# A change to a kernel

A Trainium2 kernel in Tile. Each change is traced through the code before it is run; then its result is given, and at the end why.

## The inputs

From the reference program:

~~~python
D_MODEL = 1024
BATCH = 1
SEQ = 256
DEPTH = 2
DEC_BATCH = 8
DEC_SEQ = 1
PAST_LEN = 1024
PAGE_SIZE = 128
HEAD_DIM = 64
ATT_WIDTH = D_MODEL // 2
N_HEADS = ATT_WIDTH // HEAD_DIM
N_KV = 2
HG = N_HEADS // N_KV
CMP_BLOCK = 32
CMP_STRIDE = 16
CMP_HID = 128
SLC_BLOCK = 64
N_SEL = 16
WINDOW = 512
Q_BLOCK = 128
FORCE_BONUS = 1e6
SSM_INNER = D_MODEL - ATT_WIDTH
SSM_HEAD_DIM = 64
SSM_HEADS = SSM_INNER // SSM_HEAD_DIM
SSM_GROUPS = 2
D_STATE = 64
SSM_CONV = 4
SSM_CHUNK = 128
CONV_DIM = SSM_INNER + 2 * SSM_GROUPS * D_STATE
D_FF = 2816
FFN_CONV = 3
IN_DIM = ATT_WIDTH + 6 * N_KV * HEAD_DIM + 3 * N_HEADS + SSM_INNER + CONV_DIM + SSM_HEADS
EPS = 1e-6
NEG = -1e30
BIG_POS = 2 ** 30
SCALE = HEAD_DIM ** -0.5
kernel_name = 'nsa_mamba2_hymba_convffn_decode_step'
_first_inputs = setup_inputs
_narrow_inputs = setup_inputs
~~~

The reference program's inputs, by name, type and shape:

~~~text
x_prompt: float32 [1, 256, 1024]
x_sample: float32 [8, 1, 1024]
cache_cmp_k: float32 [2, 80, 128, 2, 64]
cache_cmp_v: float32 [2, 80, 128, 2, 64]
cache_slc_k: float32 [2, 80, 128, 2, 64]
cache_slc_v: float32 [2, 80, 128, 2, 64]
state_win_k: float32 [2, 8, 512, 2, 64]
state_win_v: float32 [2, 8, 512, 2, 64]
state_ssm: float32 [2, 8, 8, 64, 64]
state_ssm_conv: float32 [2, 8, 3, 768]
state_ffn_conv: float32 [2, 8, 2, 2816]
page_table: int32 [8, 8]
c_prompt: float32 [1, 1024]
c_sample: float32 [8, 1024]
ada_w: float32 [2, 1024, 6144]
ada_b: float32 [2, 6144]
norm1_g: float32 [2, 1024]
norm2_g: float32 [2, 1024]
w_in: float32 [2, 1024, 2592]
cmpk_w1: float32 [2, 32, 64, 128]
cmpk_b1: float32 [2, 128]
cmpk_w2: float32 [2, 128, 64]
cmpv_w1: float32 [2, 32, 64, 128]
cmpv_b1: float32 [2, 128]
cmpv_w2: float32 [2, 128, 64]
ssm_conv_w: float32 [2, 4, 768]
ssm_conv_b: float32 [2, 768]
dt_bias: float32 [2, 8]
a_log: float32 [2, 8]
d_skip: float32 [2, 8]
ssm_norm_g: float32 [2, 512]
w_out: float32 [2, 1024, 1024]
ffn_w_up: float32 [2, 1024, 5632]
ffn_conv_w: float32 [2, 3, 2816]
ffn_conv_b: float32 [2, 2816]
ffn_w_down: float32 [2, 2816, 1024]
final_g: float32 [1024]
~~~

## The kernel

This version passes the check below. Parts that the changes do not touch are left out, as marked.

~~~python
from contextlib import ExitStack
import numpy as np
import concourse.bass as bass
import concourse.tile as tile
from concourse import mybir
from concourse._compat import with_exitstack
F32 = mybir.dt.float32
F32R = mybir.dt.float32r
I32 = mybir.dt.int32
AF = mybir.ActivationFunctionType
OP = mybir.AluOpType
AX = mybir.AxisListType
ET = mybir.EngineType
NL = 2
D = 1024
TP = 256
NS = 8
T = TP + NS
KC = 8
NFF = 22
PAST = 1024
NPG = 8
NPOOL = 80
NCMP = 63
EPS = 1e-6
TINY = 1.1754943508222875e-38
GELU_C = 0.7978845608028654
CONST_W = {}
from itertools import chain
ADA_BUFS = {"cmp": 3, "att": 2, "ffn": 4}
def _const_array():
    parts = []
    def add(name, a):
        a = np.asarray(a, np.float32)
        b = np.zeros((128, a.shape[1]), np.float32)
        b[:a.shape[0]] = a
        CONST_W[name] = (sum(x.shape[1] for x in parts), b.shape[1])
        parts.append(b)
    i = np.arange(128)
    slopes = 2.0 ** -(np.arange(8) + 1.0)
# ... lines 41 to 46 left out
    slope = np.where(live, slopes[h], 0.0)
    add("ident", np.eye(128))
    add("one", np.ones((128, 1)))
    tri = (i[:, None] <= i[None, :])
    add("tri", tri)
# ... lines 52 to 83 left out
    add("sum4", np.tile(np.eye(32), (4, 1)))
    add("iota", np.broadcast_to(np.arange(16.0), (128, 16)))
    return np.concatenate(parts, 1)
CONSTS = _const_array()
@with_exitstack
def decode_step(ctx, tc, I, O):
# ... lines 90 to 92 left out
        def __init__(self, name, engine):
            self.name, self.engine = name, engine
        def __getattr__(self, op):
            f = getattr(self.engine, op)
            def emit(*a, **k):
                ins = f(*a, **k)
                if self.name in pinned:
                    tc.keep_in_program_order(ins)
                return ins
            return emit
    V, S, G, PE = [Pinned(*z) for z in (("DVE", nc.vector), ("ACT", nc.scalar), ("POOL", nc.gpsimd), ("PE", nc.tensor))]
    P = ctx.enter_context(tc.tile_pool(name="sb", bufs=1))
    PS = ctx.enter_context(tc.tile_pool(name="ps", bufs=1, space=bass.MemoryType.PSUM))
# ... lines 106 to 108 left out
    def begin(name):
        c = tc.tile_pool(name=name, bufs=1, reuse_waits="tile")
        pools.append(c.__enter__())
        pools_names.append(name)
        return c
    def end(c):
        pools.pop()
        pools_names.pop()
        c.__exit__(None, None, None)
    def sb(shape, tag, bufs=1, dt=F32, pool=None):
        uid[0] += 1
        return (pool or P).tile([128] + list(shape), dt, tag=tag, bufs=bufs, name=f"{tag}_{uid[0]}")
    def ps(tag, bufs):
        uid[0] += 1
        return PS.tile([128, 512], F32, tag=tag, bufs=bufs, name=f"ps{tag}_{uid[0]}")
    def at():
        return ps("at", BANKS[0])
    def mm():
        return ps("mm", BANKS[1])
    def sx():
        return ps("at", BANKS[0])
    def fl():
        return ps("fl", 1)
    def s1(n=288):
        return sb([n], "s1", 6)
    def ph(shape, tag, bufs=1, dt=F32):
        return sb(shape, tag, bufs, dt, pools[-1])
    def small(shape, bufs=1, tag=None):
        return sb(shape, tag, bufs, F32, pools[-1])
# ... lines 138 to 140 left out
    K = {n: cst[:, o:o + w] for n, (o, w) in CONST_W.items()}
    ident, ones = K["ident"], K["one"].to_broadcast([128, 128])
    pt = P.tile([1, NS * NPG], I32, name="pt", tag="pt")
    load(pt, I["pt"])
    cT = s1()[:, :256].rearrange("p (a b) -> p a b", a=KC)
    load(cT, I["cT"])
    x = sb([KC, T], "x")
    th = s1()[:, :256].rearrange("p (a b) -> p a b", a=KC)
    S.activation(th, cT, AF.Tanh, scale=0.5)
    V.scalar_tensor_tensor(th, th, 1.0, cT, op0=OP.add, op1=OP.mult)
    cs = sb([KC, 32], "cs")
    V.tensor_scalar(cs, th, 0.5, None, op0=OP.mult)
    qz = sb([NS, 32], "qz")
    G.memset(qz, 0.0)
    def split(src, hi, lo):
        S.activation(hi, src, AF.Copy)
        V.tensor_tensor(lo, src, hi.bitcast(F32), op=OP.subtract)
    def wsplit(src):
        hi = sb([KC, 128], "whi", WB[0], F32R)
        lo = sb([KC, 128], "wlo", WB[1], F32R)
        split(src, hi, lo)
        return hi, lo
    def gemm8(out, w, a, a0=0, first=True, last=True, n=KC):
        whi, wlo = w
        ahi, alo = a
        for k in range(n):
            PE.matmul(out, whi[:, k, :], ahi[:, a0 + k, :], start=first and k == 0, stop=False)
            PE.matmul(out, whi[:, k, :], alo[:, a0 + k, :], start=False, stop=False)
            PE.matmul(out, wlo[:, k, :], ahi[:, a0 + k, :], start=False, stop=last and k == n - 1)
    def together(calls):
        for n, (out, w, a, start, stop) in enumerate(calls):
            if n == 0:
                PE.matmul(out, w, a, start=start, stop=stop)
                continue
            with tc.high_priority():
                tc.keep_in_program_order(PE.matmul(out, w, a, start=start, stop=stop))
    def rsqrt(m, y, t, ti):
        V.tensor_scalar(ti.bitcast(I32), m.bitcast(I32), 1, None, op0=OP.logical_shift_right)
        V.tensor_scalar(y.bitcast(I32), ti.bitcast(I32), -1.0, float(0x5F3759DF), op0=OP.mult, op1=OP.add)
        for _ in range(3):
            V.tensor_tensor(t, y, y, op=OP.mult)
            V.scalar_tensor_tensor(t, t, -0.5, m, op0=OP.mult, op1=OP.mult)
            V.scalar_tensor_tensor(y, t, 1.5, y, op0=OP.add, op1=OP.mult)
    rows = sb([384], "row")
    G.memset(rows, 1.0)
    def inv_roots(acc, n, scale):
        V.tensor_copy(rows[:n, :T], acc)
        o = at()
        for c in range(3):
            PE.matmul(o[:, n * c:n * c + n], rows[:n, 128 * c:128 * c + 128], ident[:n, :n], start=True, stop=True)
        m, y, t, ti = [sb([6], f"rs{i}")[:, :3 * n] for i in range(4)]
        V.tensor_scalar(m, o[:, :3 * n], scale, EPS, op0=OP.mult, op1=OP.add)
        rsqrt(m, y, t, ti)
        out = []
        for i in range(n):
            o = mm()[:, :T]
            for c in range(3):
                w = min(128, T - 128 * c)
                PE.matmul(o[:, 128 * c:128 * c + w], y[:w, n * c + i:n * c + i + 1].to_broadcast([w, 128]), ident[:w, :w],
                          start=True, stop=True)
            out.append(o)
        return out
    SUMS = []
    def square(k):
        sq = s1()[:, :T]
        S.activation(sq, x[:, k, :], AF.Square)
        if k == 0:
            SUMS.append(rows[:, :T])
            G.tensor_copy(SUMS[-1], sq)
        elif k < KC - 1:
            G.tensor_tensor(SUMS[-1], SUMS[-1], sq, op=OP.add)
        else:
            acc = at()[:1, :T]
            PE.matmul(acc, K["one"], SUMS[-1], start=True, stop=False)
            PE.matmul(acc, K["one"], sq, start=False, stop=True)
            SUMS[-1] = acc
    def norm(a, sh, hi, lo):
        rs, = inv_roots(SUMS[-1], 1, 1.0 / D)
        ts = sb([KC, NS], "ts", 1)
        V.tensor_tensor(ts, x[:, :, TP:], a[:, :, 1:9], op=OP.mult)
        V.tensor_tensor(ts, ts, rs[:, TP:].unsqueeze(1).to_broadcast([128, KC, NS]), op=OP.mult)
        V.tensor_tensor(ts, ts, sh[:, :, 1:9], op=OP.add)
        S.activation(hi[:, :, TP:], ts, AF.Copy)
        V.tensor_tensor(lo[:, :, TP:], ts, hi[:, :, TP:].bitcast(F32), op=OP.subtract)
        for k in range(KC):
            t = s1()[:, :TP]
            V.scalar_tensor_tensor(t, x[:, k, :TP], a[:, k, 0:1], rs[:, :TP], op0=OP.mult, op1=OP.mult)
            S.activation(hi[:, k, :TP], t, AF.Identity, bias=sh[:, k, 0:1])
            V.scalar_tensor_tensor(lo[:, k, :TP], t, sh[:, k, 0:1], hi[:, k, :TP].bitcast(F32), op0=OP.add,
                                   op1=OP.subtract)
    def residual(m, out, gate):
        V.scalar_tensor_tensor(x[:, m, :TP], out[:, :TP], gate[:, m, 0:1], x[:, m, :TP], op0=OP.mult, op1=OP.add)
        t = sb([NS], "rt", 2)
        V.tensor_tensor(t, out[:, TP:T], gate[:, m, 1:9], op=OP.mult)
        V.tensor_tensor(x[:, m, TP:], x[:, m, TP:], t, op=OP.add)
    def wtile(src):
        t = sb([KC, 128], "st", WB[2])
        load(t, src)
        return t
    def load_pages(dst, src, s, a0, n, p0=0, pn=NPG):
        _, ids = nc.values_load_multi_w_load_instructions(
            pt[0:1, s * NPG + p0:s * NPG + p0 + pn], engines=[ET.SP], min_val=0, max_val=NPOOL - 1,
            skip_runtime_bounds_check_because="page ids of the pool")
        for i, v in enumerate(ids):
            load(dst[:, i], src[bass.ds(v, 1), :, a0:a0 + n, :].rearrange("o p a f -> (o p) a f"))
    MOD = {}
    def run(gen):
        for _ in gen:
            pass
    def ada(l, js, wide=0):
        if l not in MOD:
            MOD[l] = sb([48, 9], "mod", 2)
            b = sb([48], "adab", 2)
            load(b, I["adab"][l])
            MOD[l, "b"] = b
        for j in js:
            acc = fl()[:, :256]
            for kk in range(0, KC, 2):
                two = []
                if wide:
                    t = ph([2, 4, 256], "cpg", wide)
                    two = [(kk, t[:, 0]), (kk + 1, t[:, 1])]
                for k in (kk, kk + 1):
                    name = pools_names[-1]
                    if not wide:
                        t = sb([4, 256], "ada", ADA_BUFS[name[:3]], F32, pools[-2] if name == "attn1" else pools[-1])
                        two.append((k, t))
                    load(two[k - kk][1], I["ada"][l, j, k])
                together([(acc[32 * g:32 * g + 32, :], cs[:, k, :], t[:, g, :], k == 1, k == KC - 2)
                          for k, t in reversed(two) for g in range(4)])
                yield
            m = sb([256], "adam", 1)
            S.activation(m, acc, AF.Copy)
            tr = fl()
            for i in range(2):
                PE.transpose(tr[:, i * 128:(i + 1) * 128], m[:, i * 128:(i + 1) * 128], ident)
            V.tensor_tensor(MOD[l][:, 8 * j:8 * j + 8, :].rearrange("p (g i) m -> p g i m", g=4),
                            tr[:, :256].rearrange("p (i g m) -> p g i m", i=2, g=4)[:, :, :, 0:9],
                            MOD[l, "b"][:, 8 * j:8 * j + 8].rearrange("p (g i) -> p g i", g=4)
                            .unsqueeze(3).to_broadcast([128, 4, 2, 9]), op=OP.add)
    def gain(l, j, ng):
        a = sb([KC, 9], "gain", 2)
        V.scalar_tensor_tensor(a, MOD[l][:, 8 * j:8 * j + 8, :], 1.0, ng.unsqueeze(2).to_broadcast([128, KC, 9]),
                               op0=OP.add, op1=OP.mult)
        return a
    PAR = {}
    def params(l):
# ... lines 288 to 292 left out
        for name, shape in PAR_SHAPES:
            n = int(np.prod(shape))
            v = t[:, o:o + n]
            o += n
            p[name] = v if len(shape) == 1 else v.rearrange(
                {2: "p (a b) -> p a b", 3: "p (a b c) -> p a b c"}[len(shape)],
                **dict(zip("ab", shape[:-1])))
# ... lines 300 to 308 left out
    def gelu2(u, n):
        for a in range(0, n, 252):
            b = min(n, a + 252)
            t = s1()[:, :b - a]
            S.activation(t, u[:, a:b], AF.Square)
            V.tensor_scalar(t, t, 0.044715, 1.0, op0=OP.mult, op1=OP.add)
            V.tensor_tensor(t, t, u[:, a:b], op=OP.mult)
            S.activation(t, t, AF.Tanh, scale=GELU_C)
            V.scalar_tensor_tensor(u[:, a:b], t, 1.0, u[:, a:b], op0=OP.add, op1=OP.mult)
    CMP = {}
    def compress(l, both, bufs):
# ... lines 320 to 323 left out
        W = {}
        def weights(kv):
            whi = ph([16, 128], f"cwh{kv * both}", 1, F32R)
            wlo = ph([16, 128], f"cwl{kv * both}", 1, F32R)
            for ab in range(2):
                split(wtile(I["cw1"][l, kv, :, 8 * ab:8 * ab + 8, :]), whi[:, 8 * ab:8 * ab + 8, :],
                      wlo[:, 8 * ab:8 * ab + 8, :])
            W[kv] = (whi, wlo)
        def pages(s, kv, n):
            t = ph([NPG, 2 if both else 1, 128], "cpg", bufs)
            load_pages(t[:, :, :n], I["cmpc"][l], s, kv, n)
            return t
        def unit(kv, sp, raws):
# ... lines 337 to 340 left out
            for jh in range(2):
# ... lines 342 to 348 left out
                for j in range(4):
                    for ab in range(2):
                        jj = ab * 8 + jh * 4 + j
                        a0 = 2 * ab
                        for w, d in ((whi, chi), (whi, clo), (wlo, chi)):
                            PE.matmul(o, w[:, jj, :], d[:, j, :, a0:a0 + 126], start=first,
                                      stop=(jh == 1 and j == 3 and ab == 1 and w is wlo))
                            first = False
            hid = ph([2, 126], "hid", 2)
            S.activation(hid, o, AF.Identity, bias=p["cb1"][:, kv:kv + 1])
# ... lines 359 to 374 left out
        late = None
        order = [(kv, sp) for sp in range(4) for kv in range(2)] if both else [(kv, sp) for kv in range(2) for sp in range(4)]
        for kv, sp in order:
            if kv not in W:
                weights(kv)
            if not both:
                raws = [pages(s, kv, 1)[:, :, 0, :] for s in (2 * sp, 2 * sp + 1)]
            elif kv == 0:
                pair = [pages(s, 0, 2) for s in (2 * sp, 2 * sp + 1)]
            if both:
# ... lines 385 to 391 left out
    def mtile(src, h, out=None):
        out = mm() if out is None else out
        gemm8(out[:, :T], wsplit(wtile(src)), h)
        return out
    def layer(l, A, pa, early, done, side, fill):
        p = PAR[l]
        def pha(shape, tag, bufs=1, dt=F32):
            return sb(shape, tag, bufs, dt, A)
# ... lines 400 to 404 left out
        for _ in range(GAP[l]):
            next(side, None)
        pb = begin(f"attn{l}") if early is None else None
        def slot(tag, shape, dt=F32):
            return sb(shape, tag, dict(whi=WB[0], wlo=WB[1], st=WB[2])[tag], dt)
        order = (0, 2, 4, 6, 1, 3, 5, 7)
        ring = []
        def fetch():
# ... lines 413 to 417 left out
            if i == 2:
                load(t, I["wst"][l, s])
                store(O["wst"][l, s], t)
                v = t.rearrange("p (a c f) -> p a c f", a=2, c=4)
                ring.append((v[:, 0], v[:, 1]))
            else:
                v = t.rearrange("p (c a f) -> p c a f", a=2, c=4)
                load_pages(v, I["slcc"][l], s, 0, 2, 4 * i, 4)
                ring.append((v[:, :, 0, :], v[:, :, 1, :]))
        first = iter(()) if early is None else early()
        w = sb([KC, 32], "st", WB[2])
        load(w, I["wgd"][l])
        o = mm()
        for k4 in range(0, KC, 4):
            for n in range(2):
                for c in range(4):
                    PE.matmul(o[32 * c:32 * c + 32, :T], w[:, k4 + c, :], h[n][:, k4 + c, :].bitcast(F32),
                              start=k4 == 0 and n == 0, stop=k4 > 0 and n == 1)
        S.activation(rows[:, :T], o[:, :T], AF.Copy)
        gdp = at()
        gdv = gdp[:, :96].rearrange("p (t c) -> p t c", t=3)
        for t in range(3):
            PE.matmul(gdv[:, t, :], rows[:, t * 128:(t + 1) * 128], K["sum4"], start=True, stop=True)
        gates = pha([3, 24], "gates", 1)
        S.activation(gates, gdv[:, :, :24], AF.Exp, scale=-1.0)
        V.tensor_scalar(gates, gates, 1.0, None, op0=OP.add)
        V.reciprocal(gates, gates)
        dt = pha([3, 8], "dt", 1)
        V.tensor_tensor(dt, gdv[:, :, 24:32], p["dtb"].unsqueeze(1).to_broadcast([128, 3, 8]), op=OP.add)
        mx, sz, sy, sa = [pha([3, 8], f"sp{i}") for i in range(4)]
        V.tensor_scalar(mx, dt, 0.0, None, op0=OP.max)
        V.scalar_tensor_tensor(sz, mx, -2.0, dt, op0=OP.mult, op1=OP.add)
        S.activation(sz, sz, AF.Exp)
        V.tensor_scalar(sy, sz, 2.0, None, op0=OP.add)
        V.reciprocal(sy, sy)
        V.tensor_tensor(sz, sz, sy, op=OP.mult)
        V.tensor_tensor(sy, sz, sz, op=OP.mult)
# ... lines 455 to 457 left out
        V.scalar_tensor_tensor(sa, sa, 1.0, sz, op0=OP.add, op1=OP.mult)
        V.scalar_tensor_tensor(dt, sa, 2.0, mx, op0=OP.mult, op1=OP.add)
        ea = pha([8], "ea")
        S.activation(ea, p["alog"], AF.Exp)
        dta = pha([3, 8], "dta", 1)
        V.scalar_tensor_tensor(dta, dt, -1.0, ea.unsqueeze(1).to_broadcast([128, 3, 8]), op0=OP.mult, op1=OP.mult)
        cst_in = pha([6, 32], "cstin", 1)
        load(cst_in, I["convst"][l])
        cout = pha([6, 35], "cout", 1)
        xc = pha([6, 288], "xc", 1)
        for m in range(6):
# ... lines 469 to 481 left out
            for k in range(1, 4):
                V.scalar_tensor_tensor(a, r[:, k:k + 288], p["convh"][:, m, k:k + 1], a, op0=OP.mult, op1=OP.add)
            t = s1()
            S.activation(t, a, AF.Tanh)
            V.scalar_tensor_tensor(xc[:, m, :], t, 1.0, a, op0=OP.add, op1=OP.mult)
        store(O["conv"][l], cout)
        zz = pha([4, T], "zz", 1)
        def gating():
            for m in range(4):
                split(wtile(I["win"][l, 16 + m]), *spare)
                o = mm()
                gemm8(o[:, :T], spare, h, n=4, last=False)
                yield
                gemm8(o[:, :T], [z[:, 4:] for z in spare], h, 4, first=False, n=4)
                t = s1()[:, :T]
                S.activation(t, o[:, :T], AF.Tanh, scale=0.5)
                V.scalar_tensor_tensor(zz[:, m, :], t, 1.0, o[:, :T], op0=OP.add, op1=OP.mult)
                yield
            outs.append(sb([KC, T], "hhi", 1, F32R))
            outs.append(sb([KC, T], "hlo", 1, F32R))
        q = pha([4, T], "q", 1)
        kv = pha([6, T], "kv", 1)
        for m in list(range(4, 10)) + list(range(4)):
# ... lines 505 to 511 left out
            if m < 4:
                S.activation(q[:, m, :], o[:, :T], AF.Copy, scale=0.125)
            else:
                S.activation(kv[:, m - 4, :], o[:, :T], AF.Copy)
        store(O["kv"][l], kv)
        vt = pha([2, 2, 128], "vt", 1)
        vn = pha([2, 128], "vn", 1)
        for b, m in ((0, 3), (1, 5)):
            o = at()
            for t in range(2):
                PE.transpose(o[:, t * 128:(t + 1) * 128], kv[:, m, t * 128:(t + 1) * 128], ident)
            PE.transpose(o[:8, 256:384], kv[:, m, TP:], ident)
            S.activation(vt[:, b], o[:, :256].rearrange("p (t f) -> p t f", t=2), AF.Copy)
            S.activation(vn[:8, b], o[:8, 256:384], AF.Copy)
# ... lines 526 to 530 left out
        def samples():
# ... lines 532 to 574 left out
            V.tensor_copy(imp, imp_p[:, :16])
            V.tensor_reduce(st4[:, 4:5], imp[:, 1:15], axis=AX.X, op=OP.min)
            pen = small([16], 1, "pen")
            V.memset(pen, 0.0)
# ... lines 579 to 584 left out
            pct = sx()
            PE.transpose(pct[:NCMP, :128], pcg, ident)
            pcT = small([128], 1, "pg")
            S.activation(pcT[:NCMP], pct[:NCMP, :128], AF.Copy)
            yield
            def base(i, sc):
                G.iota(sc, pattern=[[1, 512]], base=(-1024, -512, -512)[i], channel_multiplier=0,
                       allow_small_or_imprecise_dtypes=True)
                if i == 2:
                    V.tensor_scalar(sc, sc, K["slope"], None, op0=OP.mult)
                    return
                v = sc.rearrange("p (b k) -> p b k", k=64)
                V.scalar_tensor_tensor(v, v, K["slope"], pen[:, 8 * i:8 * i + 8].unsqueeze(2).to_broadcast([128, 8, 64]),
                                       op0=OP.mult, op1=OP.add)
            def scores(i, sc):
                o = sx()
                for n, s in enumerate(order):
                    c = s // 2
                    PE.matmul(o[32 * c:32 * c + 32, :], qz[:, s, :], ring[NS * i + n][0], start=s % 2 == 0, stop=s % 2 == 1)
                V.tensor_tensor(sc, sc, o, op=OP.add)
            def transposed(sc, pT):
                o = mm()
                for j in range(4):
                    PE.transpose(o[:, j * 128:(j + 1) * 128], sc[:, j * 128:(j + 1) * 128], ident)
                S.activation(pT, o.rearrange("p (a b) -> p a b", a=4), AF.Copy)
            def values(i, pT, out, cmp=False):
                Ov = mm()[:, :256].rearrange("p (s f) -> p s f", s=2)
                for sp in range(2):
                    if cmp:
                        for c in range(4):
                            rows = slice(32 * c, 32 * c + 32)
                            PE.matmul(Ov[rows, sp, :], pcT[:NCMP, rows], vc[:NCMP, 2 * c + sp, :], start=sp == 0, stop=False,
                                      skip_group_check=True)
                    for ch in range(4):
                        for c in range(4):
                            rows = slice(32 * c, 32 * c + 32)
                            PE.matmul(Ov[rows, sp, :], pT[:, ch, rows], ring[NS * i + 4 * sp + c][1][:, ch, :],
                                      start=sp == 0 and ch == 0 and not cmp, stop=sp == 1 and ch == 3, skip_group_check=True)
                    for c in range(4):
                        fetch()
                if out is None:
                    out = small([128], 1, "ov" + "s-w"[i])
                    V.tensor_scalar(out, Ov[:, 0, :], K["rmask"][:, 0:1], None, op0=OP.mult)
                else:
                    V.scalar_tensor_tensor(out, Ov[:, 0, :], K["rmask"][:, 0:1], out, op0=OP.mult, op1=OP.add)
                V.scalar_tensor_tensor(out, Ov[:, 1, :], K["rmask"][:, 1:2], out, op0=OP.mult, op1=OP.add)
# ... lines 631 to 635 left out
            for i in range(2):
# ... lines 637 to 643 left out
                if i == 0:
# ... lines 645 to 647 left out
                    V.tensor_tensor(sm[:, 4:5], sm[:, 2:3], sm[:, 3:4], op=OP.add)
                else:
                    V.tensor_scalar(sm[:, 5:6], sm[:, 0:1], -1.0, sm[:, 1:2], op0=OP.mult, op1=OP.min)
                    V.tensor_tensor(sm[:, 6:7], sm[:, 5:6], sm[:, 1:2], op=OP.subtract)
                    S.activation(sc, sc, AF.Exp, bias=sm[:, 5:6], accum_out=sm[:, 7:8])
# ... lines 653 to 696 left out
            o = sx()
            PE.transpose(o[:, :128], ov, ident)
            os_ = small([128], 1, "os_")
            S.activation(os_, o[:, :128], AF.Copy)
# ... lines 701 to 708 left out
        def blocks():
            hp = ph([2, 15, 2], "hp", 1)
            for b in range(2):
                raw = [wtile(I["cw1"][l, b, :, 8 * ab:8 * ab + 8, :]) for ab in range(2)]
                o = at()
                for g in range(2):
                    dup = s1()[:, :128]
                    G.tensor_copy(dup.rearrange("p (a d) -> p a d", a=2),
                                  ident[:, g * 64:g * 64 + 64].unsqueeze(1).to_broadcast([128, 2, 64]))
                    PE.matmul(o[:, g * 256:(g + 1) * 256], dup, kv[:, b, :TP], start=True, stop=True)
                kd = s1()[:, :272].rearrange("p (j n g) -> p j n g", j=8, g=2)
                G.memset(kd[:, :, 16, :], 0.0)
                for j2 in range(2):
                    S.activation(kd[64 * j2:64 * j2 + 64, :, :16, :], o[64 * j2:64 * j2 + 64].rearrange(
                        "p (g n j e) -> p e j n g", g=2, n=16, e=2)[:, j2], AF.Copy)
                yield
                acc = at()
                for ab in range(2):
                    for j in range(8):
                        c = 32 * (j % 4)
                        PE.matmul(acc[c:c + 32, :128], kd[:, j, ab:ab + 16, :].rearrange("p n g -> p (n g)"), raw[ab][:, j, :], start=ab == 0 and j < 4,
                                  stop=ab == 1 and j >= 4)
                part = s1()[:, :128]
                S.activation(part, acc[:, :128], AF.Copy)
                PE.matmul(acc[:, 128:160], part, K["sum4"], start=True, stop=True)
                S.activation(hp[:, b].rearrange("p n g -> p (n g)"), acc[:, 128:158], AF.Identity, bias=p["cb1"][:, b:b + 1])
                yield
            gelu2(hp.rearrange("p b n g -> p (b n g)"), 60)
            kvp = at()
            for g in range(2):
                PE.matmul(kvp[64 * g:64 * g + 64, :15], p["w2h"][:, 0, :], hp[:, 0, :, g], start=True, stop=True)
# ... lines 740 to 747 left out
            pp = ph([8, 2, 15], "pp", 1)
            o = at()
            for j in range(4):
                for t in range(2):
# ... lines 752 to 759 left out
            V.tensor_reduce(pmx, pv, axis=AX.X, op=OP.max)
            V.tensor_tensor(pv, pv, pmx.unsqueeze(2).to_broadcast([128, 16, 15]), op=OP.subtract)
            S.activation(pv, pv, AF.Exp)
            V.tensor_tensor(pp, pp, K["pmask"].rearrange("p (t n) -> p t n", t=2).unsqueeze(1).to_broadcast([128, 8, 2, 15]),
                            op=OP.mult)
            V.tensor_reduce(pmx, pv, axis=AX.X, op=OP.add)
            V.tensor_scalar(pmx, pmx, 1e-30, None, op0=OP.max)
            V.reciprocal(pmx, pmx)
            V.tensor_tensor(pmx.rearrange("p (h t) -> p h t", t=2), pmx.rearrange("p (h t) -> p h t", t=2),
                            gates[:, 0:2, 0:8].rearrange("p t h -> p h t"), op=OP.mult)
            V.tensor_tensor(pv, pv, pmx.unsqueeze(2).to_broadcast([128, 16, 15]), op=OP.mult)
            branch["p"], branch["v"] = pp, vcp
        def prompt():
            def scores(j, b, km):
                sc = ph([2, 3, 128], "psc", PSC)
                sm = small([2, 8], 2, "psm")
                o = [at() for _ in range(2)]
                for a, n in ((0, 128), (128, 256)):
                    for g in range(2):
# ... lines 779 to 800 left out
            def transposed(sc):
                out = []
                for g in range(2):
                    o = mm()
                    for a in range(3):
                        PE.transpose(o[:, a * 128:(a + 1) * 128], sc[:, g, a, :], ident)
                    out.append(ph([3, 128], "pT2", 2))
                    S.activation(out[g], o[:, :384].rearrange("p (a b) -> p a b", a=3), AF.Copy)
                return out
            def values(pT, acc, b):
                for a in range(2):
                    for g in range(2):
                        gs = slice(64 * g, 64 * g + 64)
                        PE.matmul(acc[gs, 128 * a:256], vt[:, b, a, gs], pT[g][:, 2 * a:2 + a, :], start=b == 0 and a == 0,
                                  stop=False)
            waiting, pT3 = [], None
            for i in range(8 + LAG):
                if pT3 is not None:
                    for g in range(2):
                        gs = slice(64 * g, 64 * g + 64)
                        PE.matmul(acc[gs, :], branch["v"][:15, gs], pT3[:15, g, :], start=False, stop=True)
                    split(acc, outs[0][:, j, :TP], outs[1][:, j, :TP])
                    pT3 = None
                if i < 8:
                    waiting.append(scores(i // 2, i % 2, (2, 4)[i % 2]))
                yield
                if i < LAG:
# ... lines 828 to 838 left out
                if b == 1:
                    run(blk)
                    run(gates_z)
                    o = at()
                    for z in range(4):
                        PE.transpose(o[:15, z * 128:(z + 1) * 128], branch["p"][:, 4 * (z // 2) + j, z % 2, :], ident)
                    pT3 = ph([2, 256], "pT3", 1)
                    S.activation(pT3[:15], o[:15].rearrange("p (g t) -> p g t", g=2), AF.Copy)
                yield
            for g in range(2):
                gs = slice(64 * g, 64 * g + 64)
                PE.matmul(acc[gs, :], branch["v"][:15, gs], pT3[:15, g, :], start=False, stop=True)
            split(acc, outs[0][:, j, :TP], outs[1][:, j, :TP])
        y = ph([4, T], "y", 1)
        spare = [slot(n, [KC, 128], F32R) for n in ("whi", "wlo")]
        outs = []
        def mb():
            return ps("at", BANKS[0])
        def space_prompt():
            csp = mb()
# ... lines 859 to 874 left out
            for c in range(2):
                o = mb()
                for m in range(4):
                    PE.transpose(o[:, m * 128:(m + 1) * 128], xc[:, m, c * 128:(c + 1) * 128], ident)
                yield
                V.tensor_tensor(xdt[:, c], o.rearrange("p (h e) -> p h e", h=8), dt[:, c, :].unsqueeze(2).to_broadcast([128, 8, 64]),
                                op=OP.mult)
            o = mb()
            for c in range(2):
                PE.transpose(o[:, c * 128:(c + 1) * 128], xc[:, 4, c * 128:(c + 1) * 128], ident)
            S.activation(bt, o[:, :256].rearrange("p (c l) -> p c l", c=2), AF.Copy)
            ee = cbee[:, 1]
            we = small([2, 8], 1, "we")
            dec = small([4], 1, "dec")
            LM = []
            for c in range(2):
                lm = slot(("whi", "wlo")[c], [8, 128])
                LM.append(lm)
                for hh in range(2):
                    o = mb()
                    for i in range(4):
                        PE.matmul(o[:, i * 128:(i + 1) * 128], dta[:, c, 4 * hh + i:4 * hh + i + 1].to_broadcast([128, 128]),
                                  K["tri"], start=True, stop=True)
                    for i in range(4):
# ... lines 899 to 908 left out
                    V.tensor_tensor(lm[:, 4 * hh:4 * hh + 4, :], lm[:, 4 * hh:4 * hh + 4, :],
                                    cb[:, hh, c, :].unsqueeze(1).to_broadcast([128, 4, 128]), op=OP.mult)
            S.activation(we, we, AF.Exp)
            for c in range(2):
                V.tensor_tensor(xw[:, c], xdt[:, c], we[:, c, :].unsqueeze(2).to_broadcast([128, 8, 64]), op=OP.mult)
            yield
            stp = mb()
# ... lines 916 to 921 left out
            hf = ph([4, 64], "hf", 1)
            V.tensor_tensor(hf, hs, dec.unsqueeze(2).to_broadcast([128, 4, 64]), op=OP.mult)
            V.tensor_tensor(hf, hf, stp[:, 256:512].rearrange("p (h e) -> p h e", h=4), op=OP.add)
            store(O["ssmp"][l], hf.rearrange("p h e -> p (h e)"))
# ... lines 926 to 944 left out
        def space_samples():
# ... lines 946 to 949 left out
            for i in range(2):
                PE.transpose(o[:8, i * 8:(i + 1) * 8], dd[:8, 8 * i:8 * i + 8], ident[:8, :8])
            ddT = small([16], 1, "ddT")
            S.activation(ddT[:8], o[:8, :16], AF.Copy)
            o = mb()
            for m in range(4):
                sel = s1()[:8, :128]
                G.tensor_copy(sel.rearrange("p (a d) -> p a d", a=2),
                              ident[:8, 2 * m:2 * m + 2].unsqueeze(2).to_broadcast([8, 2, 64]))
                PE.matmul(o[:, m * 16:(m + 1) * 16], sel, ddT[:8, :16], start=True, stop=True)
            dtx = small([4, NS], 1, "dtx")
# ... lines 961 to 966 left out
            for i in range(2):
                PE.transpose(o[:8, i * 128:(i + 1) * 128], xc[:, 4 + i, 259::4], ident)
            bc = small([2, 128], 1, "bc")
            S.activation(bc[:8], o[:8, :256].rearrange("p (b n) -> p b n", b=2), AF.Copy)
            ys = small([4, NS], 1, "ys")
            bds = [ph([1024], "mam", 2) for _ in range(2)]
            for g in range(2):
                V.tensor_tensor(bds[g][:8].rearrange("p (b s n) -> p b s n", b=2, s=NS),
                                bc[:8, :, 64 * g:64 * g + 64].unsqueeze(2).to_broadcast([8, 2, NS, 64]),
                                ident[:8, :8].unsqueeze(1).unsqueeze(3).to_broadcast([8, 2, NS, 64]), op=OP.mult)
            for g in range(2):
                yield
                h0 = slot("st", [2, NS, 64])
                load(h0, I["ssm"][l, :, 2 * g:2 * g + 2])
                G.tensor_tensor(h0, h0, dec_s[:, 2 * g:2 * g + 2, :].unsqueeze(3).to_broadcast([128, 2, NS, 64]), op=OP.mult)
                u = slot("st", [2, NS, 64])
                for b in range(2):
                    o = mb()
                    PE.matmul(o, ones[:8, :], bds[g][:8, 512 * b:512 * b + 512], start=True, stop=True)
                    yield
                    ov_ = o.rearrange("p (s n) -> p s n", s=NS)
                    for i in range(2):
                        if b == 0:
                            V.tensor_tensor(u[:, i], dtx[:, 2 * g + i, :].unsqueeze(2).to_broadcast([128, NS, 64]), ov_,
                                            op=OP.mult)
                        else:
                            V.tensor_tensor(u[:, i], h0[:, i], ov_, op=OP.mult)
                    if b == 0:
# ... lines 995 to 998 left out
        def gate():
            run(gates_z)
            acc = at()[:2, :T]
            for g in range(2):
                for i in range(2):
# ... lines 1004 to 1007 left out
                    V.scalar_tensor_tensor(y[:, m, :], y[:, m, :], 0.5, zz[:, m, :], op0=OP.mult, op1=OP.mult)
                    sq = s1()[:, :T]
                    S.activation(sq, y[:, m, :], AF.Square)
                    PE.matmul(acc, K["two"][:, 2 * g:2 * g + 2], sq, start=m == 0, stop=m == 3)
            yield
            roots = inv_roots(acc, 2, 1.0 / 256)
            yield
            for g in range(2):
# ... lines 1016 to 1020 left out
            for m in range(KC):
# ... lines 1022 to 1026 left out
                split(w, hi, lo)
                o = mm()
                gemm8(o[:, :T], (hi, lo), outs, 4, n=4)
                residual(m, o, mod[:, 16:24, :])
# ... lines 1031 to 1043 left out
        for m in range(KC):
# ... lines 1045 to 1047 left out
            split(w, hi, lo)
            o = mm()
            gemm8(o[:, :T], (hi, lo), outs, 0, n=4)
            if m:
                square(m - 1)
            residual(m, o, mod[:, 16:24, :])
        square(KC - 1)
        hhi = sb([KC, T], "hhi", 1, F32R)
        hlo = sb([KC, T], "hlo", 1, F32R)
# ... lines 1057 to 1062 left out
        AH = [ph([KC, T], "act", 6, F32R) for _ in range(3)]
        AL = [ph([KC, T], "act", 6, F32R) for _ in range(3)]
        bg = [compress(l + 1, 0, 4), chain(ada(l, (5,)), ada(l + 1, (0, 1)))] if l + 1 < NL else [iter(()), ada(l, (5,))]
        for f in range(NFF):
            if f % 2 == 0:
                next(bg[0], None)
            if f % 2 == 0 or f < 4:
                next(bg[1], None)
            o = mtile(I["wup"][l, 2 * f], h)
            r = sb([282], "xr", 2)
            G.memset(r[:, 0:2], 0.0)
            G.tensor_copy(r[:, 258:282], fst[:, f, :])
            S.activation(r[:, 2:258], o[:, :TP], AF.Copy)
            S.activation(r[:, 260:282:3], o[:, TP:T], AF.Copy)
            G.tensor_copy(fout[:, f, :], r[:, 256:282])
            a = sb([280], "xa", 2)
            S.activation(a, r[:, 0:280], AF.Identity, scale=p["ffnh"][:, f, 0:1], bias=p["ffnh"][:, f, 3:4])
            for k in range(1, 3):
                V.scalar_tensor_tensor(a, r[:, k:k + 280], p["ffnh"][:, f, k:k + 1], a, op0=OP.mult, op1=OP.add)
            t = s1()[:, :280]
            S.activation(t, a, AF.Tanh)
            V.scalar_tensor_tensor(a, t, 1.0, a, op0=OP.add, op1=OP.mult)
            o = mtile(I["wup"][l, 2 * f + 1], h, at())
            u = s1()[:, :T]
            V.tensor_tensor(u[:, :TP], a[:, :TP], o[:, :TP], op=OP.mult)
            V.tensor_tensor(u[:, TP:], a[:, 258:280:3], o[:, TP:T], op=OP.mult)
            split(u, AH[f // 8][:, f % 8, :], AL[f // 8][:, f % 8, :])
        store(O["ffn"][l], fout)
        for b in bg:
            run(b)
        rest = ada(l + 1, (2, 3)) if l + 1 < NL else iter(())
        steps = DOWN
        o = None
        for b in range(NFF):
                if b % 2 == 0 and steps:
                    steps -= 1
                    next(rest, None)
                whi, wlo = wsplit(wtile(I["wdn"][l, b]))
                for i in range(8):
                    m, k = divmod(b * 8 + i, NFF)
                    if k == 0:
                        o = mm()
                    ah, al = AH[k // 8][:, k % 8, :], AL[k // 8][:, k % 8, :]
                    PE.matmul(o[:, :T], whi[:, i, :], ah, start=k == 0, stop=False)
                    PE.matmul(o[:, :T], whi[:, i, :], al, start=False, stop=False)
                    PE.matmul(o[:, :T], wlo[:, i, :], ah, start=False, stop=k == NFF - 1)
                    if k == NFF - 1:
                        residual(m, o, mod[:, 40:48, :])
                    if k == NFF // 2 and m:
                        square(m - 1)
        square(KC - 1)
        end(pf)
        return rest
    params(0)
    pa = begin("att0")
    A = pools[-1]
    p0 = begin("cmp0")
    units = compress(0, 1, 4)
    load(x, I["xT"])
    shift = ada(0, (0, 1), 4)
    for k in range(KC - 1):
        square(k)
    for _ in range(3):
        next(shift)
    load(cst, I["consts"])
    square(KC - 1)
    run(shift)
    for _ in range(FIRST):
        next(units)
    params(1)
    rest = layer(0, A, pa, lambda: units, lambda: end(p0), ada(0, (2, 3)), [ada(0, (4,))])
    pa = begin("att1")
    layer(1, pools[-1], pa, None, lambda: None, chain(rest, ada(1, (4,))), [])
    rs, = inv_roots(SUMS[-1], 1, 1.0 / D)
    fg = sb([KC], "fg", 1)
    load(fg, I["fg"])
    for k in range(KC):
        t = s1()[:, :T]
        V.scalar_tensor_tensor(t, x[:, k, :], fg[:, k:k + 1], rs, op0=OP.mult, op1=OP.mult)
        (nc.sync, nc.scalar)[k % 2].dma_start(O["y"][:, k, :], t)
PAR_SHAPES = [("ng1", (8,)), ("ng2", (8,)), ("convw", (6, 5)), ("ffnw", (NFF, 4)), ("dtb", (8,)), ("alog", (8,)),
              ("dsk", (4,)), ("sng", (4,)), ("cb1", (2,)), ("cw2", (2, 64))]
PAR_OFF = {}
_o = 0
for _n, _s in PAR_SHAPES:
    PAR_OFF[_n] = _o
    _o += int(np.prod(_s))
WB = (3, 3, 4)
PAGES, PSC = 8, 3
BANKS = (4, 2)
LAG = 2
WAITS = (0, 0, 0, 1, 1)
SEQ = ("ZBPPMASZPZMBMZZASPSZPPPPSPZAMMMBPSPPZMMAPMMBPPMMSAPBMSPMSASPMBZSMPSPMMSPSPMMPSPPPPPMPPPMPPPMSSSPMAMPAPPMMAPPMMSMP",) * 2
CYCLE = "PMZSPAMPSMPBMZ"
GAP = (0, 0)
DOWN = 4
PINS = ()
FIRST, EARLY = 1, 1
SX, SZ, SQ = 1, 1, 1
RATE = (1, 1, 2, 1)
OUTS = {"y": (128, KC, T), "kv": (NL, 128, 6, T), "wst": (NL, NS, 128, 1024),
        "ssmp": (NL, 128, 256), "ssms": (NL, 128, 4, NS, 64), "conv": (NL, 128, 6, 35), "ffn": (NL, 128, NFF, 26)}
def _layout(inp):
    f = {k: np.asarray(v) for k, v in inp.items()}
    A = {}
    ca = np.ascontiguousarray
    A["consts"] = CONSTS
    A["pt"] = f["page_table"].reshape(1, -1).astype(np.int32)
    tok = np.concatenate([f["x_prompt"][0], f["x_sample"][:, 0]], 0)
    A["xT"] = ca(tok.reshape(T, KC, 128).transpose(2, 1, 0))
    c = np.concatenate([f["c_prompt"], f["c_sample"], np.zeros((23, D), np.float32)], 0)
    A["cT"] = ca(c.reshape(32, KC, 128).transpose(2, 1, 0))
    A["ada"] = ca(f["ada_w"].reshape(NL, KC, 128, 6, 4, 256).transpose(0, 3, 1, 2, 4, 5))
    A["adab"] = ca(f["ada_b"].reshape(NL, 48, 128).transpose(0, 2, 1))
    def vec(a, n):
        return a.reshape(NL, n, 128).transpose(0, 2, 1)
    dsk = np.repeat(f["d_skip"], 64, axis=1)
    rep = lambda a: np.broadcast_to(a[:, None, :], (NL, 128, a.shape[1]))
    parts = {
        "ng1": vec(f["norm1_g"], 8), "ng2": vec(f["norm2_g"], 8),
        "convw": np.concatenate([f["ssm_conv_w"], f["ssm_conv_b"][:, None]], 1).reshape(NL, 5, 6, 128).transpose(0, 3, 2, 1),
        "ffnw": np.concatenate([f["ffn_conv_w"], f["ffn_conv_b"][:, None]], 1).reshape(NL, 4, NFF, 128).transpose(0, 3, 2, 1),
        "dtb": rep(f["dt_bias"]), "alog": rep(f["a_log"]),
        "dsk": vec(dsk, 4), "sng": vec(f["ssm_norm_g"], 4),
        "cb1": np.stack([f["cmpk_b1"], f["cmpv_b1"]], 2),
        "cw2": np.stack([f["cmpk_w2"], f["cmpv_w2"]], 2),
    }
    A["par"] = ca(np.concatenate([parts[n].reshape(NL, 128, -1) for n, _ in PAR_SHAPES], 2))
    w = f["w_in"]
# ... lines 1192 to 1198 left out
    def tiles(a):
        n, kk, m = a.shape
        return ca(a.reshape(n, kk // 128, 128, m // 128, 128).transpose(0, 3, 2, 1, 4))
# ... lines 1202 to 1211 left out
    def w1(a):
        return a.reshape(NL, 16, 2, 64, 128).transpose(0, 2, 3, 1, 4).reshape(NL, 128, 16, 128)
    A["cw1"] = ca(np.stack([w1(f["cmpk_w1"]), w1(f["cmpv_w1"])], 1))
    def cmp(a):
        b = a.reshape(NL, NPOOL, 8, 8, 2, 2, 64)
        return b.transpose(0, 1, 4, 6, 3, 2, 5).reshape(NL, NPOOL, 128, 128)
# ... lines 1218 to 1233 left out
def _outputs(r):
# ... lines 1235 to 1238 left out
    for i in range(4):
        out.append(ca(kv[:, i, :TP]).reshape(NL, 1, TP, 2, 64))
        out.append(ca(kv[:, i, TP:]).reshape(NL, NS, 1, 2, 64))
    w = r["wst"].reshape(NL, NS, 128, 2, 4, 128)
    wk = w[:, :, :, 0].transpose(0, 1, 3, 4, 2).reshape(NL, NS, 512, 128)
    wv = w[:, :, :, 1].transpose(0, 1, 3, 2, 4).reshape(NL, NS, 512, 128)
    for old, i in ((wk, 4), (wv, 5)):
        out.append(ca(kv[:, i, :TP]).reshape(NL, 1, TP, 2, 64))
        out.append(np.concatenate([old[:, :, 1:], kv[:, i, TP:][:, :, None]], 2).reshape(NL, NS, 512, 2, 64))
    hf = r["ssmp"].reshape(NL, 2, 64, 4, 64).transpose(0, 1, 3, 4, 2)
    out.append(ca(hf).reshape(NL, 1, 8, 64, 64))
    out.append(ca(r["ssms"].reshape(NL, 128, 4, NS, 64).transpose(0, 3, 2, 1, 4)).reshape(NL, NS, 8, 64, 64))
    cv = r["conv"].reshape(NL, 128, 6, 35).transpose(0, 3, 2, 1).reshape(NL, 35, 768)
    out.append(ca(cv[:, None, :3]))
    out.append(ca(cv[:, 3:].reshape(NL, NS, 4, 768)[:, :, 1:]))
    fo = r["ffn"].reshape(NL, 128, NFF, 26).transpose(0, 3, 2, 1).reshape(NL, 26, 2816)
    out.append(ca(fo[:, None, :2]))
    out.append(ca(fo[:, 2:].reshape(NL, NS, 3, 2816)[:, :, 1:]))
    return tuple(out)
def kernel(**inputs):
    import concourse.bacc as _bacc
    from concourse.bass_utils import run_bass_kernel_spmd as _run
    arrays = _layout(inputs)
    nc = _bacc.Bacc("TRN2", target_bir_lowering=False, num_devices=1)
    I, O, feed = {}, {}, {}
    for n, a in arrays.items():
        feed[f"in_{n}_dram"] = np.ascontiguousarray(a)
        I[n] = nc.dram_tensor(f"in_{n}_dram", a.shape, mybir.dt.from_np(a.dtype), kind="ExternalInput").ap()
    for n, shape in OUTS.items():
        O[n] = nc.dram_tensor(f"out_{n}_dram", shape, F32, kind="ExternalOutput").ap()
# ... lines 1269 to 1273 left out
~~~

## The check

Each version is built for the chip and then run in the instruction-level simulator with its race detector on. The run must end, and the outputs must be finite and agree with the reference within bounds. A version can fail by a data race, a semaphore race, a deadlock, NaN or inf, wrong values, a read of memory that it has not written, or a refusal by the build. The simulator fills memory that was never written with NaN and refuses most reads of bytes that still belong to an earlier tile. Tile gives a tile its slot at its first write; tiles of one tag take their slots in the order in which the code first writes them, while other ready work may be reordered; a deadlock over slots is found when the kernel is built. The race detector takes semaphore waits and drains, with what follows from them, as order. Queue order serves between TensorE's matmuls and transposes, except in the row-tile case below; on another engine it does not order a compute instruction's write after an earlier compute instruction's read, whatever the distance. It also counts as data races, when nothing orders them, two engines on one PSUM bank and 32-partition quadrant, reads included; two matmuls from different row tiles of one tiling mode into one bank and quadrant; and two Pool instructions in which different Q7 cores both read or both write the same 16 partitions, the cores being counted from each operand's start partition. A wait on an engine's compute instruction covers its earlier compute instructions. Most reads of SBUF or PSUM bytes last written under another tensor's name are refused, padding included.

## Change 1, to the kernel above

~~~diff
--- before.py
+++ after.py
@@ -205,17 +205,41 @@
         sq = s1()[:, :T]
         S.activation(sq, x[:, k, :], AF.Square)
         if k == 0:
-            SUMS.append(rows[:, :T])
-            G.tensor_copy(SUMS[-1], sq)
-        elif k < KC - 1:
-            G.tensor_tensor(SUMS[-1], SUMS[-1], sq, op=OP.add)
-        else:
-            acc = at()[:1, :T]
-            PE.matmul(acc, K["one"], SUMS[-1], start=True, stop=False)
-            PE.matmul(acc, K["one"], sq, start=False, stop=True)
-            SUMS[-1] = acc
+            G.tensor_copy(rows[:, :T], sq)
+        elif k < KC - 2:
+            G.tensor_tensor(rows[:, :T], rows[:, :T], sq, op=OP.add)
+        if k < KC - 2:
+            return
+        if k == KC - 2:
+            SUMS.append(at())
+            for c in range(3):
+                PE.matmul(SUMS[-1][:, c:c + 1], rows[:, 128 * c:128 * c + 128], K["one"], start=c == 0, stop=False,
+                          skip_group_check=True)
+        for c in range(3):
+            w = min(128, T - 128 * c)
+            PE.matmul(SUMS[-1][:w, c:c + 1], sq[:, 128 * c:128 * c + w], K["one"], start=False, stop=k == KC - 1,
+                      skip_group_check=True)
+    def root():
+        m, y, t, u = [sb([6], f"rs{i}")[:, :3] for i in range(4)]
+        V.tensor_scalar(m, SUMS[-1][:, :3], 1.0 / D, EPS, op0=OP.mult, op1=OP.add)
+        V.tensor_scalar(y.bitcast(I32), m.bitcast(I32), -0.5, float(0x5F3759DF), op0=OP.mult, op1=OP.add)
+        V.tensor_tensor(t, y, y, op=OP.mult)
+        V.scalar_tensor_tensor(t, t, -0.5, m, op0=OP.mult, op1=OP.mult)
+        V.scalar_tensor_tensor(y, t, 1.5, y, op0=OP.add, op1=OP.mult)
+        V.tensor_tensor(t, y, y, op=OP.mult)
+        V.tensor_tensor(t, t, m, op=OP.mult)
+        V.scalar_tensor_tensor(u, t, -10.0 / 3.0, t, op0=OP.add, op1=OP.mult)
+        V.scalar_tensor_tensor(y, u, 5.0, y, op0=OP.add, op1=OP.mult)
+        d = s1()
+        V.scalar_tensor_tensor(d[:, :256].rearrange("p (c t) -> p c t", c=2),
+                               y[:, 0:2].unsqueeze(2).to_broadcast([128, 2, 128]), 0.375,
+                               ident.unsqueeze(1).to_broadcast([128, 2, 128]), op0=OP.mult, op1=OP.mult)
+        V.tensor_scalar(d[:, 256:T], ident[:, :NS], y[:, 2:3], 0.375, op0=OP.mult, op1=OP.mult)
+        o = mm()[:, :T]
+        PE.matmul(o, ones, d[:, :T], start=True, stop=True)
+        return o
     def norm(a, sh, hi, lo):
-        rs, = inv_roots(SUMS[-1], 1, 1.0 / D)
+        rs = root()
         ts = sb([KC, NS], "ts", 1)
         V.tensor_tensor(ts, x[:, :, TP:], a[:, :, 1:9], op=OP.mult)
         V.tensor_tensor(ts, ts, rs[:, TP:].unsqueeze(1).to_broadcast([128, KC, NS]), op=OP.mult)
@@ -1133,7 +1157,7 @@
     rest = layer(0, A, pa, lambda: units, lambda: end(p0), ada(0, (2, 3)), [ada(0, (4,))])
     pa = begin("att1")
     layer(1, pools[-1], pa, None, lambda: None, chain(rest, ada(1, (4,))), [])
-    rs, = inv_roots(SUMS[-1], 1, 1.0 / D)
+    rs = root()
     fg = sb([KC], "fg", 1)
     load(fg, I["fg"])
     for k in range(KC):
~~~

### Trace

1. The diff, hunk by hunk.
 - `square`: the Pool running sum stays in `rows[:, :T]`, but now only for k = 0..5. At k = KC-2 = 6 an `at` PSUM tile is appended to `SUMS`, and three matmuls with `rows` stationary and `K["one"]` moving write columns 0..2. At k = 6 and k = 7 three more matmuls add `sq`.
 - `root` (new): tags `rs0`..`rs3`, one `s1` tile, one `mm` bank, and `ident` and `ones`.
 - `norm`: `rs = root()` replaces `inv_roots(SUMS[-1], 1, 1.0 / D)`.
 - Tail: the same replacement. `inv_roots` remains for `gate` with n = 2.

2. `square` shapes. T = 264. For k = 0, `G.tensor_copy(rows[:, :T], sq)`; for k = 1..5 the add. At k = 6, `elif k < KC - 2` is false and the early return is skipped. The three reads are `rows[:, 0:128]`, `[128:256]` and `[256:384]`. Columns 264..383 were filled by `G.memset(rows, 1.0)`, and the printed later writers touch only `:T`, so column 2 on partitions 8..127 becomes 128, which is finite. The `sq` matmuls use w = 128, 128 and 8, inside the 264 columns. At k = 7 the same three run with `stop=True`. Every square 0..7 is counted once.

3. PSUM bits. The c = 0 matmul has `start=c == 0`, so it clears the whole bank on the four quadrants its 128 output partitions cover. Columns 1 and 2 then meet clear bits and overwrite. The `sq` matmuls find the bits of their columns set and add. Column 2 with w = 8 touches quadrant 0 only, and its other 24 partitions keep their data. Does `start=False` on c = 1, 2 inherit stale sums? The Trainium skill's PSUM page makes the clear bank-wide, so no. Partitions 8..127 of column 2 never see a stop, but the page says `last_mm` has no observable effect, and `skip_group_check=True` is set. All matmuls use K = 128 from partition 0, hence one row tile.

4. Life of the `at` bank. It is now first written at k = 6 and read after k = 7. In the down loop, `square(6)` falls at m = 7, k = 11; after it come `mm` matmuls and `ada`, which uses `fl`. In the output loop, `square(6)` is called at m = 7 and `square(7)` follows after the residual. There are four `at` slots and no printed `at()` between the two calls, so no slot cycle appears there.

5. `root` arithmetic. m = sum/1024 + EPS. The seed is bits × -0.5 + 0x5F3759DF, the usual one without the explicit shift; fp32 rounding of the integers is tiny beside the seed's own error. One Newton step leaves y wrong by about 0.2 percent. Then t = m·y², u = (t - 10/3)·t, and y becomes (u + 5)·y, scaled later by 0.375: 0.375·(5 - 10t/3 + t²) = (15 - 10t + 3t²)/8, the third-order step. Its remaining error is near 1e-8, so the values close.

6. `root` broadcast. `d[:, :256]` viewed as (c, t) receives y[:, c]·0.375 on the diagonal of each 128 block, and `d[:, 256:264]` receives y[:, 2] against `ident[:, :8]`. With `ones` stationary, out[p, n] is the column sum of d, which is the root of token n on every partition. `d` is a 288-wide tile, so 264 fits. Vector has one PSUM input in the first line of `root`; the output tile is one bank. Off-diagonal zeros multiply finite y. Legal.

7. Who writes each operand before its first read? `rows`: the memset, then Pool. `sq`: the activation just above. `K["one"]` is a slice of `cst`, from `K = {n: cst[:, o:o + w] ...}`. The printed writer of `cst` is `load(cst, I["consts"])`, near the end of `decode_step`. The order there is:
 `load(x, I["xT"])`, then `shift = ada(0, (0, 1), 4)`, then `for k in range(KC - 1): square(k)`, then three `next(shift)`, then `load(cst, I["consts"])`, then `square(KC - 1)`.
 `range(KC - 1)` is 0..6. Trips 0..5 return before any matmul. Trip 6 is k = KC-2, and it issues `PE.matmul(SUMS[-1][:, c:c + 1], rows[:, ...], K["one"], ...)` for c = 0..2, plus three more with `sq`. All six read `K["one"]` ahead of the load in program order.

8. Could that read be covered some other way? In the old code trips 0..6 touched only ACT and Pool; `K["one"]` entered at k = 7, after the load. `ada` uses `ident` only after its fourth yield, and three `next(shift)` calls stop at the third, so the load was placed just before the first constant reader. `compress(0, 1, 4)` is a generator not yet advanced. Lines 138 to 140, where `cst` is presumably declared, are left out, as is part of 106 to 108; no printed line before trip 6 fills the column, and the full load stands later. Tile derives dependencies from the order of the code, so a read placed before the load gains no wait on it; the load would instead be held behind the read.

9. Consequence. The six matmuls of trip 6 read one column of `cst` with nothing written in it, on every schedule. The tile has not even had its first write, which is where its slot is given. Whether this surfaces as a refusal at that read or as NaN in the layer-0 sums, the cause is a read before any write. Later layers call `square` after the load and are sound.

10. Remaining places. The tail `root()` reads the `SUMS[-1]` left by the last down loop, and `SUMS` is appended again at each k = 6, so the latest tile is used. `rows` is rewritten by the gate path and by `S.activation(rows[:, :T], o[:, :T], AF.Copy)` after the k = 6 matmuls have read it; these are tracked accesses to one tile.

11. Weighing. The arithmetic, shapes, PSUM bits and bank life hold. The prologue fault is certain: `square(6)` uses the constant column before `load(cst, I["consts"])`. Forecast: the check fails first by a read of memory that was never written, with NaN or a build refusal as other ways the same fault could be reported.

Verdict before the run: it reads memory that it has not written, or goes out of bounds (chance of passing: 4 in 100).

### Result

The version read memory that it had not written, or went out of bounds.

~~~text
RuntimeError: Attempt to read data for sbuf tensor cst_1_61 (id: 6) accessed memory that's uninitialized
~~~

## Trying a fix

Step 7 found this fault, and step 9 its consequence: the tensor `cst_1_61` (id 6) is `cst`, read through `K["one"]` by `square(6)` before its load. This repair places trip `KC - 2` after that load and keeps the load's own place.

~~~diff
--- before.py
+++ after.py
@@ -1145,9 +1145,10 @@
     load(x, I["xT"])
     shift = ada(0, (0, 1), 4)
-    for k in range(KC - 1):
+    for k in range(KC - 2):
         square(k)
     for _ in range(3):
         next(shift)
     load(cst, I["consts"])
+    square(KC - 2)
     square(KC - 1)
     run(shift)
~~~

Trips 0 to 5 touch only ACT and Pool, and both trips that read `K["one"]` now follow the load, so their matmuls wait for it. All eight squares are still summed once, and no tile or PSUM slot is added. The `at` tile is written and completed in adjacent calls. The risk left is a second fault in the column sums or in `root`, which the early stop hid; steps 2 to 6 argue against one. Chance of passing: 88 in 100.

The patched version passed the check.

The run confirms that trip 6 after the load ends the refused read; the patched version was not run on a chip. The patch cures the fault: the matmuls on `K["one"]` now wait for its load. It gives up only the place of `square(6)`, square included, ahead of the three `next(shift)` calls. The later loops call `square` after the load, so no other printed place needs mending. That the named tensor is the tile behind `cst` rests on left-out lines, though its name fits.

## Why change 1 failed

The rule comes from the check: a version can fail by a read of memory that it has not written; here a matmul's read of `cst` was refused. Tile takes order from the code, so a read placed before a load gains no wait on it. A chip would be harmed too: the code lets the matmuls sum with whatever bytes lay in the column (not run).

The trace in hindsight. The forecast before the run was right, by the real cause; steps 7 and 8 decided it by setting the trip count against the place of the load.

Step 4 is false in "after it come `mm` matmuls and `ada`, which uses `fl`". In the down loop, m = 7 and k = 11 is index 7·22 + 11 = 165, so b = 20, i = 5. `DOWN` is 4, and `steps` is spent at b = 0, 2, 4, 6, so no `ada` step follows in that loop.

Step 9's remark that the tile had no first write rests on left-out lines (138 to 140). The message settles that the read is refused rather than carried on as NaN. The pass of the patched version settles the arithmetic and the bits within the simulator only.

To carry over. When a change moves the first use of a loaded constant to an earlier loop trip, find each place that runs that trip and check that the load stands before it in program order.
